# A change to a kernel

A Trainium2 kernel in Tile. Each change is traced through the code before it is run; then its result is given, and at the end why.

## The inputs

From the reference program:

~~~python
D_MODEL = 1024
BATCH = 1
SEQ = 1024
DEPTH = 1
CHUNK = 64
HEAD_DIM = 64
N_HEADS_A = 8
N_HEADS_B = 8
WIDTH_A = N_HEADS_A * HEAD_DIM
WIDTH_B = N_HEADS_B * HEAD_DIM
LEFT_CHUNKS = 8
BAND = (LEFT_CHUNKS + 1) * CHUNK
REL_CLIP = 256
N_REL = 2 * REL_CLIP + 1
SB_BLOCK = 128
D_FF = -(-8 * D_MODEL // (3 * 256)) * 256
IN_COLS = 3 * WIDTH_A + 3 * WIDTH_B + 2 * D_MODEL
DEEPNORM_ALPHA = (2 * DEPTH) ** 0.25
DEEPNORM_BETA = (8 * DEPTH) ** -0.25
LN_EPS = 1e-5
kernel_name = "hybrid_chunk_relbias_stickbreaking_deepnorm"
_drawn_inputs = setup_inputs
def setup_inputs(seed: int = 0) -> dict:
    key = jax.random.key(seed)
    ks = jax.random.split(key, 16)
    D = D_MODEL
    x = jax.random.normal(ks[0], (BATCH, SEQ, D), jnp.float32)
    w_in = jax.random.normal(ks[1], (DEPTH, D, IN_COLS), jnp.float32) * D ** -0.5
    col_scale = jnp.concatenate([
        jnp.ones((2 * WIDTH_A,)), jnp.full((WIDTH_A,), DEEPNORM_BETA),
        jnp.ones((2 * WIDTH_B,)), jnp.full((WIDTH_B,), DEEPNORM_BETA),
        jnp.ones((2 * D,))]).astype(jnp.float32)
    w_in = w_in * col_scale
    b_gate = 0.01 * jax.random.normal(ks[2], (DEPTH, 2 * D), jnp.float32)
    rel_bias = 0.1 * jax.random.normal(ks[3], (DEPTH, N_HEADS_A, N_REL), jnp.float32)
    w_proj_a = jax.random.normal(ks[4], (DEPTH, WIDTH_A, D), jnp.float32) * WIDTH_A ** -0.5
    w_proj_b = jax.random.normal(ks[5], (DEPTH, WIDTH_B, D), jnp.float32) * WIDTH_B ** -0.5
    w_out = jax.random.normal(ks[6], (DEPTH, D, D), jnp.float32) * (D ** -0.5 * DEEPNORM_BETA)
    ln1_g = 1.0 + 0.02 * jax.random.normal(ks[7], (DEPTH, D), jnp.float32)
    ln1_b = 0.02 * jax.random.normal(ks[8], (DEPTH, D), jnp.float32)
    w_ffn_in = jax.random.normal(ks[9], (DEPTH, D, 2 * D_FF), jnp.float32) * D ** -0.5
    w_ffn_out = jax.random.normal(ks[10], (DEPTH, D_FF, D), jnp.float32) * (D_FF ** -0.5 * DEEPNORM_BETA)
    ln2_g = 1.0 + 0.02 * jax.random.normal(ks[11], (DEPTH, D), jnp.float32)
    ln2_b = 0.02 * jax.random.normal(ks[12], (DEPTH, D), jnp.float32)
    return {"x": x, "w_in": w_in, "b_gate": b_gate, "rel_bias": rel_bias,
            "w_proj_a": w_proj_a, "w_proj_b": w_proj_b, "w_out": w_out,
            "ln1_g": ln1_g, "ln1_b": ln1_b, "w_ffn_in": w_ffn_in,
            "w_ffn_out": w_ffn_out, "ln2_g": ln2_g, "ln2_b": ln2_b}
def setup_inputs(seed=0):
    import zlib
    import numpy as np
    out = dict(_drawn_inputs(seed))
    spreads = {}
    factors = {'b_gate': 64.0,
     'rel_bias': 8.0,
     'w_proj_a': 3.309,
     'ln1_g': 2.749,
     'ln1_b': 2.86,
     'ln2_g': 7.991,
     'ln2_b': 8.159}
    for name, (base, spread) in spreads.items():
        noise = np.random.default_rng([zlib.crc32(name.encode()), seed]).standard_normal(out[name].shape)
        drawn = base * np.exp(spread * noise) if base else spread * noise
        out[name] = __import__('jax').numpy.asarray(drawn.astype(out[name].dtype))
    for name, factor in factors.items():
        out[name] = (out[name] * factor).astype(out[name].dtype)
    return out
~~~

## The kernel

This version passes the check below.

~~~python
from contextlib import ExitStack
import numpy as np
import concourse.bacc as _bacc
import concourse.bass as bass
import concourse.tile as tile
from concourse import bass_utils, mybir
from concourse.masks import make_identity
from concourse._compat import with_exitstack
F32 = mybir.dt.float32
F32R = mybir.dt.float32r
BF16 = mybir.dt.bfloat16
AF = mybir.ActivationFunctionType
ALU = mybir.AluOpType
PSUM = bass.MemoryType.PSUM
DRAM = bass.MemoryType.DRAM
P = 128
S = 1024
D = 1024
KT = D // P
DH = 64
N_PAIR = 4
N_REL = 513
D_FF = 2816
NF = D_FF // P
FG = 2
ALPHA = 2.0 ** 0.25
EPS = 1e-5
BIG = 1e30
HW = 512
BUFS = dict(xt=16, qs=3, kh=3, kl=2, v=6, bw=6, kp=3, pt=3, yt=1, wr=2, wh=3, wl=3)
@with_exitstack
def hybrid_trunk_kernel(ctx: ExitStack, tc, x, w_in, b_gate, rel_bias, w_proj_a,
                        w_proj_b, w_out, ln1_g, ln1_b, w_ffn_in, w_ffn_out,
                        ln2_g, ln2_b, out):
    nc = tc.nc
    big = ctx.enter_context(tc.tile_pool(name="big", bufs=1))
    cst = ctx.enter_context(tc.tile_pool(name="cst", bufs=1))
    sml = ctx.enter_context(tc.tile_pool(name="sml", bufs=4))
    ps = ctx.enter_context(tc.tile_pool(name="ps", bufs=1, space=PSUM))
    dr = ctx.enter_context(tc.tile_pool(name="dr", bufs=1, space=DRAM))
    def slot(tag, name, dtype=F32):
        return big.tile([P, 1024], dtype, tag=tag, name=name, bufs=BUFS[tag])
    PSB = dict(mm=2, sc=3, tr=2, pv=1)
    def bank(tag, name):
        return ps.tile([P, HW], F32, tag=tag, name=name, bufs=PSB[tag])
    ident = cst.tile([P, P], F32, name="ident")
    make_identity(nc, ident)
    identb = cst.tile([P, P], BF16, name="identb")
    make_identity(nc, identb)
    maskb = cst.tile([P, P], BF16, name="maskb")
    nc.gpsimd.memset(maskb, 0.0)
    nc.gpsimd.affine_select(maskb, maskb, pattern=[[1, P]], compare_op=ALU.is_gt,
                            fill=-BIG, base=0, channel_multiplier=-1)
    neghalf = cst.tile([P, 1], F32, name="neghalf")
    nc.gpsimd.memset(neghalf, -0.5)
    xh = [slot("xt", f"xh{k}", F32R) for k in range(KT)]
    xl = [slot("xt", f"xl{k}", F32R) for k in range(KT)]
    def split_psum(dst_h, dst_l, src):
        nc.scalar.copy(dst_h, src)
        nc.vector.tensor_tensor(dst_l, src, dst_h.bitcast(F32), ALU.subtract)
    def load_w(pieces, name, hi_eng, tags=("wh", "wl")):
        raw = slot("wr", f"wr_{name}")
        hi = slot(tags[0], f"wh_{name}", F32R)
        lo = slot(tags[1], f"wl_{name}", F32R)
        for off, n, src in pieces:
            dst = raw[:, off:off + n]
            if len(src.shape) == 3:
                dst = dst.rearrange("p (k c) -> p k c", k=src.shape[1])
            nc.sync.dma_start(dst, src)
        if hi_eng is nc.scalar:
            nc.scalar.copy(hi, raw)
        else:
            hi_eng.tensor_copy(hi, raw)
        nc.vector.tensor_tensor(lo, raw, hi.bitcast(F32), ALU.subtract)
        return hi, lo
    def w_cols(w, c0, n=P):
        return w[:, c0:c0 + n].rearrange("(k p) c -> p k c", p=P)
    xraw = []
    for t in range(KT):
        xr = slot("bw", f"xraw{t}")
        nc.sync.dma_start(xr, x[t * P:(t + 1) * P, :])
        xraw.append(xr)
        if t % 4 == 3:
            hf = t // 4
            for k in range(KT):
                tp = bank("tr", f"xt_ps{hf}_{k}")
                for j in range(4):
                    nc.tensor.transpose(tp[:, j * P:(j + 1) * P],
                                        xraw[4 * hf + j][:, k * P:(k + 1) * P], ident)
                cs = slice(hf * HW, (hf + 1) * HW)
                split_psum(xh[k][:, cs], xl[k][:, cs], tp)
    rel_sb = slot("kp", "rel_sb")[0:8, 0:896]
    rel_in = slot("kp", "rel_in")[0:8, 0:N_REL]
    nc.sync.dma_start(rel_in, rel_bias)
    nc.vector.tensor_copy(rel_sb[:, 383:896], rel_in[:, ::-1])
    nc.vector.tensor_copy(rel_sb[:, 0:383], rel_in[:, 512:513].to_broadcast([8, 383]))
    rel_dr = dr.tile([8, 896], F32, name="rel_dr")
    nc.sync.dma_start(rel_dr, rel_sb)
    bg_in = slot("pt", "bg_in")[0:16, 0:P]
    nc.sync.dma_start(bg_in, b_gate.rearrange("(c p) -> c p", p=P))
    bg = cst.tile([P, 16], F32, name="bg")
    bg_ps = bank("tr", "bg_ps")
    nc.tensor.transpose(bg_ps[:, 0:16], bg_in, ident[0:16, 0:16])
    nc.vector.tensor_copy(bg, bg_ps[:, 0:16])
    def mm3(acc, pairs):
        n = len(pairs)
        i = 0
        for lh, ll, rh, rl in pairs:
            nc.tensor.matmul(acc, lh, rh, start=(i == 0), stop=False)
            nc.tensor.matmul(acc, lh, rl, start=False, stop=False)
            i += 1
            nc.tensor.matmul(acc, ll, rh, start=False, stop=(i == n))
    def project_v(base, grp):
        w = []
        for j in range(2):
            src = w_in[j * HW:(j + 1) * HW, base + grp * 256:base + (grp + 1) * 256]
            w.append(load_w([(0, 1024, src.rearrange("(k p) c -> p k c", p=P))],
                            f"v{base}_{grp}_{j}", nc.gpsimd))
        vs = [slot("v", f"v{base}_{grp}_{h}", F32R).rearrange("p (t c) -> p t c", t=8)
              for h in range(4)]
        for tt in range(0, 8, 2):
            acc = bank("mm", f"vps{base}_{grp}_{tt}")
            for u in range(2):
                ts_ = slice((tt + u) * P, (tt + u + 1) * P)
                pr = []
                for k in range(KT):
                    cs = slice((k % 4) * 256, (k % 4 + 1) * 256)
                    pr.append((xh[k][:, ts_], xl[k][:, ts_], w[k // 4][0][:, cs], w[k // 4][1][:, cs]))
                mm3(acc[:, u * 256:(u + 1) * 256], pr)
            a3 = acc.rearrange("p (t c) -> p t c", t=2)
            for h in range(4):
                split_psum(vs[h][:, tt:tt + 2, 0:DH], vs[h][:, tt:tt + 2, DH:P],
                           a3[:, :, h * DH:(h + 1) * DH])
        return vs
    def project_qk(base, pair, sgn):
        qs = [slot("qs", f"qs{base}_{pair}_{h}", F32R) for h in range(2)]
        kh = [slot("kh", f"kh{base}_{pair}_{h}", F32R) for h in range(2)]
        kl = slot("kl", f"kl{base}_{pair}", F32R)
        scale = 0.125 * sgn
        for which in range(2):
            c0 = base + which * 512 + pair * P
            wh, wl = load_w([(0, 1024, w_cols(w_in, c0))], f"qk{c0}", nc.gpsimd)
            for hf in range(2):
                cs = slice(hf * HW, (hf + 1) * HW)
                acc = bank("mm", f"qkps{c0}_{hf}")
                mm3(acc, [(wh[:, k * P:(k + 1) * P], wl[:, k * P:(k + 1) * P],
                           xh[k][:, cs], xl[k][:, cs]) for k in range(KT)])
                for h in range(2):
                    r = slice(h * DH, (h + 1) * DH)
                    o = slice((1 - h) * DH, (2 - h) * DH)
                    if which == 0:
                        nc.scalar.activation(qs[h][r, cs], acc[r], AF.Copy, scale=scale)
                        nc.vector.scalar_tensor_tensor(
                            qs[h][o, cs], acc[r], scale, qs[h][r, cs].bitcast(F32),
                            ALU.mult, ALU.subtract)
                    else:
                        nc.scalar.copy(kh[h][r, cs], acc[r])
                        nc.scalar.copy(kh[h][o, cs], acc[r])
                        nc.vector.tensor_tensor(kl[r, cs], acc[r],
                                                kh[h][r, cs].bitcast(F32), ALU.subtract)
        return qs, kh, kl
    def scores(name, qs, kh, kl, h, b, c0, n, masked):
        r = slice(h * DH, (h + 1) * DH)
        qsl = slice(b * P, (b + 1) * P)
        ksl = slice(b * P + c0, b * P + c0 + n)
        sc = bank("sc", name)
        nc.tensor.matmul(sc[:, 0:n], qs[:, qsl], kh[:, ksl], start=True, stop=False)
        if masked:
            nc.tensor.matmul(sc[:, 0:P], identb, maskb, start=False, stop=False)
        nc.tensor.matmul(sc[:, 0:n], qs[r, qsl], kl[r, ksl], start=False, stop=True)
        return sc
    def weigh_values(name, wt, g, reach, v, yt, h):
        pv = bank("pv", f"pv_{name}")
        first = True
        q0 = 4 * g
        kbs = [kb for kb in range(q0, 8)]
        kbs.sort(key=lambda kb: (not (kb - reach <= q0 and kb >= q0 + 3), kb))
        for i, kb in enumerate(kbs):
            lo_q = max(q0, kb - reach)
            hi_q = min(q0 + 3, kb)
            n = (hi_q - lo_q + 1) * P
            tp = bank("tr", f"tp_{name}_{kb}")
            for qb in range(lo_q, hi_q + 1):
                nc.tensor.transpose(tp[:, (qb - lo_q) * P:(qb - lo_q + 1) * P],
                                    wt[qb - q0][:, (kb - qb) * P:(kb - qb + 1) * P], ident)
            pt = slot("pt", f"pt_{name}_{kb}", F32R)
            split_psum(pt[:, 0:n], pt[:, HW:HW + n], tp[:, 0:n])
            cs = slice((lo_q - q0) * P, (lo_q - q0) * P + n)
            last = i == len(kbs) - 1
            mms = [(pv[:, cs], v[:, kb, :], pt[:, 0:n]),
                   (pv[0:DH, cs], v[:, kb, 0:DH], pt[:, HW:HW + n])]
            for u, (o_, l_, r_) in enumerate(mms[::-1] if last else mms):
                nc.tensor.matmul(o_, l_, r_, start=first, stop=(last and u == 1))
                first = False
        r = slice(h * DH, (h + 1) * DH)
        gs = slice(g * HW, (g + 1) * HW)
        nc.scalar.copy(yt[r, gs], pv[DH:P])
        nc.vector.tensor_tensor(yt[r, gs], pv[0:DH], yt[r, gs], ALU.add)
    def attend_a(head, h, qs, kh, kl, v, yt):
        braw = slot("kp", f"braw{head}")
        src = rel_dr[head:head + 1, 0:640]
        nc.sync.dma_start(braw[:, 0:640],
                          bass.AP(tensor=src.tensor, offset=src.offset, ap=[[1, P], [1, 640]]))
        bias = slot("kp", f"bias{head}")
        nc.scalar.activation(bias[:, 0:640], braw[:, 0:640][:, ::-1],
                             AF.Copy, scale=-1.0)
        nc.gpsimd.memset(bias[0:DH, 576:640], BIG)
        nc.gpsimd.memset(bias[DH:P, 0:DH], BIG)
        for g in range(2):
            wt = []
            for b in range(4 * g, 4 * g + 4):
                nm = f"a{head}_{b}"
                w = min(5, 8 - b) * P
                s = slot("bw", f"s_{nm}")
                st = sml.tile([P, 4], F32, name=f"st_{nm}", tag="st", bufs=8)
                cuts = [(0, 320), (320, 320)] if w == 640 else [(0, w)]
                for i, (c0, n) in enumerate(cuts):
                    sc = scores(f"sc_{nm}_{i}", qs, kh, kl, h, b, c0, n, False)
                    nc.vector.tensor_tensor_reduce(
                        out=s[:, c0:c0 + n], in0=sc[:, 0:n], in1=bias[:, c0:c0 + n],
                        op0=ALU.add, op1=ALU.min, scale=1.0,
                        scalar=(3.0e38 if i == 0 else st[:, 0:1]), accum_out=st[:, i:i + 1])
                m = len(cuts) - 1
                nc.scalar.activation(s[:, 0:w], s[:, 0:w], AF.Exp, bias=st[:, m:m + 1],
                                     scale=-1.0, accum_out=st[:, 2:3])
                nc.vector.reciprocal(st[:, 3:4], st[:, 2:3])
                nc.vector.tensor_scalar(s[:, 0:w], s[:, 0:w], st[:, 3:4], None, ALU.mult)
                wt.append(s)
            weigh_values(f"a{head}_{g}", wt, g, 4, v, yt, h)
    def attend_b(head, h, qs, kh, kl, v, yt):
        for g in range(2):
            wt = []
            for b in range(4 * g, 4 * g + 4):
                nm = f"b{head}_{b}"
                w = (8 - b) * P
                be = slot("bw", f"be_{nm}")
                kp = slot("kp", f"kp_{nm}")
                for c0 in range(0, w, HW):
                    n = min(HW, w - c0)
                    sc = scores(f"sc_{nm}_{c0}", qs, kh, kl, h, b, c0, n, c0 == 0)
                    nc.scalar.activation(kp[:, c0:c0 + n], sc[:, 0:n], AF.Sigmoid, scale=-1.0)
                    nc.scalar.activation(be[:, c0:c0 + n], sc[:, 0:n], AF.Sigmoid)
                nc.vector.tensor_tensor_scan(kp[:, 0:w - 1], kp[:, 0:w - 1], kp[:, 0:w - 1],
                                             1.0, ALU.mult, ALU.bypass)
                nc.vector.tensor_tensor(be[:, 1:w], be[:, 1:w], kp[:, 0:w - 1], ALU.mult)
                wt.append(be)
            weigh_values(f"b{head}_{g}", wt, g, 8, v, yt, h)
    y_dr = [dr.tile([P, 1024], F32, name=f"y_dr{i}") for i in range(8)]
    for br in range(2):
        base = br * 1536
        vs = None
        for pair in range(N_PAIR):
            if pair % 2 == 0:
                vs = project_v(base + 1024, pair // 2)
            qs, kh, kl = project_qk(base, pair, -1.0 if br == 0 else 1.0)
            yt = slot("yt", f"yt{br}_{pair}")
            for h in range(2):
                (attend_a, attend_b)[br](2 * pair + h, h, qs[h], kh[h], kl,
                                         vs[(pair % 2) * 2 + h], yt)
            nc.sync.dma_start(y_dr[br * 4 + pair], yt)
    gtag = ["v", "v", "v", "v", "qs", "kh", "kl", "v", "v", "qs", "qs", "kh", "kh", "kl",
            "yt", "pt"]
    gates = []
    for c in range(8):
        for br in range(2):
            i = 2 * c + br
            c0 = 3072 + br * 1024 + c * P
            wh, wl = load_w([(0, 1024, w_cols(w_in, c0))], f"g{c0}", nc.gpsimd)
            gt = slot(gtag[i], f"gate{i}")
            for hf in range(2):
                cs = slice(hf * HW, (hf + 1) * HW)
                acc = bank("mm", f"gps{i}_{hf}")
                mm3(acc, [(wh[:, k * P:(k + 1) * P], wl[:, k * P:(k + 1) * P],
                           xh[k][:, cs], xl[k][:, cs]) for k in range(KT)])
                col = br * 8 + c
                nc.scalar.activation(gt[:, cs], acc, AF.Sigmoid, bias=bg[:, col:col + 1])
            gates.append(gt)
    ytag = ["bw"] * 6 + ["kp"] * 2 + ["xt"] * 8
    yh, yl = [], []
    for i in range(8):
        raw = slot("wr", f"yraw{i}")
        nc.sync.dma_start(raw, y_dr[i])
        hi = slot(ytag[2 * i], f"yh{i}", F32R)
        lo = slot(ytag[2 * i + 1], f"yl{i}", F32R)
        nc.scalar.copy(hi, raw)
        nc.vector.tensor_tensor(lo, raw, hi.bitcast(F32), ALU.subtract)
        yh.append(hi)
        yl.append(lo)
    mtag = ["xt"] * 8 + gtag[:8]
    mh, ml = [], []
    for c in range(8):
        src = [w.rearrange("(k p) c -> p k c", p=P)[:, :, c * P:(c + 1) * P]
               for w in (w_proj_a, w_proj_b)]
        wh, wl = load_w([(0, 512, src[0]), (512, 512, src[1])], f"y{c}", nc.gpsimd)
        hi = slot(mtag[2 * c], f"mh{c}", F32R)
        lo = slot(mtag[2 * c + 1], f"ml{c}", F32R)
        for hf in range(2):
            cs = slice(hf * HW, (hf + 1) * HW)
            g2 = []
            for br in range(2):
                acc = bank("sc", f"yps{c}_{hf}_{br}")
                mm3(acc, [(wh[:, k * P:(k + 1) * P], wl[:, k * P:(k + 1) * P],
                           yh[k][:, cs], yl[k][:, cs]) for k in range(4 * br, 4 * br + 4)])
                g = gates[2 * c + br][:, cs]
                nc.vector.tensor_tensor(g, acc, g, ALU.mult)
                g2.append(g)
            nc.gpsimd.tensor_tensor(g2[0], g2[0], g2[1], ALU.add)
            nc.scalar.copy(hi[:, cs], g2[0])
            nc.vector.tensor_tensor(lo[:, cs], g2[0], hi[:, cs].bitcast(F32), ALU.subtract)
        mh.append(hi)
        ml.append(lo)
    def bcast(src, name):
        t = slot("pt", name)
        nc.sync.dma_start(t, bass.AP(tensor=src.tensor, offset=src.offset, ap=[[0, P], [1, D]]))
        return t
    def layer_norm(t, g, b, name):
        st = sml.tile([P, 12], F32, name=f"bn_{name}", tag="bn")
        mv = sml.tile([P, 3], F32, name=f"mv_{name}", tag="mv")
        for hf in range(2):
            nc.vector.bn_stats(st[:, 6 * hf:6 * hf + 6], t[:, hf * HW:(hf + 1) * HW])
        nc.vector.bn_aggr(mv[:, 0:2], st)
        nc.vector.tensor_scalar(mv[:, 2:3], mv[:, 1:2], EPS, None, ALU.add)
        nc.gpsimd.tensor_tensor(mv[:, 2:3], mv[:, 2:3], neghalf, ALU.pow)
        nc.vector.scalar_tensor_tensor(t, t, mv[:, 0:1], g, ALU.subtract, ALU.mult)
        nc.vector.scalar_tensor_tensor(t, t, mv[:, 2:3], b, ALU.mult, ALU.add)
    acc_t = []
    for tt in range(8):
        a = slot(gtag[8 + tt], f"acc{tt}")
        nc.sync.dma_start(a, x[tt * P:(tt + 1) * P, :])
        acc_t.append(a)
    g1 = bcast(ln1_g, "ln1g")
    b1 = bcast(ln1_b, "ln1b")
    x1h, x1l = [None] * 8, [None] * 8
    wo_tags = [[("bw", "bw")] * 3 + [("kp", "kp")], [("xt", "xt")] * 4]
    x1tag = [("bw", "bw")] * 3 + [("kp", "kp")] + [("xt", "xt")] * 4
    for half_k in range(2):
        wo = [load_w([(0, 1024, w_out[(4 * half_k + j) * P:(4 * half_k + j + 1) * P, :])],
                     f"o{half_k}_{j}", nc.scalar, wo_tags[half_k][j]) for j in range(4)]
        for tt in range(8):
            ts_ = slice(tt * P, (tt + 1) * P)
            for hf in range(2):
                cs = slice(hf * HW, (hf + 1) * HW)
                acc = bank("mm" if hf == 0 else "sc", f"ops{half_k}_{tt}_{hf}")
                mm3(acc, [(mh[4 * half_k + j][:, ts_], ml[4 * half_k + j][:, ts_],
                           wo[j][0][:, cs], wo[j][1][:, cs]) for j in range(4)])
                nc.vector.scalar_tensor_tensor(
                    acc_t[tt][:, cs], acc_t[tt][:, cs], ALPHA if half_k == 0 else 1.0, acc,
                    ALU.mult, ALU.add)
            if half_k == 1:
                layer_norm(acc_t[tt], g1, b1, f"1_{tt}")
                if tt % 4 == 3:
                    hf = tt // 4
                    cs = slice(hf * HW, (hf + 1) * HW)
                    for k in range(KT):
                        if hf == 0:
                            x1h[k] = slot(x1tag[k][0], f"x1h{k}", F32R)
                            x1l[k] = slot(x1tag[k][1], f"x1l{k}", F32R)
                        tp = bank("tr", f"x1ps{hf}_{k}")
                        for j in range(4):
                            nc.tensor.transpose(tp[:, j * P:(j + 1) * P],
                                                acc_t[4 * hf + j][:, k * P:(k + 1) * P], ident)
                        split_psum(x1h[k][:, cs], x1l[k][:, cs], tp)
    g2_ = bcast(ln2_g, "ln2g")
    b2_ = bcast(ln2_b, "ln2b")
    htag = mtag[8:]
    for gi in range(NF // FG):
        hh, hl, wo = [], [], []
        for j in range(FG):
            f = gi * FG + j
            w_gu = [load_w([(0, 1024, w_cols(w_ffn_in, u * D_FF + f * P))], f"f{u}_{f}",
                           nc.scalar) for u in range(2)]
            hi = slot(htag[(4 * gi + 2 * j) % 8], f"hh{f}", F32R)
            lo = slot(htag[(4 * gi + 2 * j + 1) % 8], f"hl{f}", F32R)
            for hf in range(2):
                cs = slice(hf * HW, (hf + 1) * HW)
                pg = []
                for u in range(2):
                    acc = bank("sc", f"gu{f}_{hf}_{u}")
                    wh, wl = w_gu[u]
                    mm3(acc, [(wh[:, k * P:(k + 1) * P], wl[:, k * P:(k + 1) * P],
                               x1h[k][:, cs], x1l[k][:, cs]) for k in range(KT)])
                    pg.append(acc)
                tmp = slot("kp", f"h{f}_{hf}")[:, 0:HW]
                nc.scalar.activation(tmp, pg[0], AF.Silu)
                nc.vector.tensor_tensor(tmp, pg[1], tmp, ALU.mult)
                nc.scalar.copy(hi[:, cs], tmp)
                nc.vector.tensor_tensor(lo[:, cs], tmp, hi[:, cs].bitcast(F32), ALU.subtract)
            hh.append(hi)
            hl.append(lo)
            wo.append(load_w([(0, 1024, w_ffn_out[f * P:(f + 1) * P, :])], f"fo{f}",
                             nc.gpsimd, ("xt", "xt")))
        for tt in range(8):
            ts_ = slice(tt * P, (tt + 1) * P)
            for hf in range(2):
                cs = slice(hf * HW, (hf + 1) * HW)
                acc = bank("mm" if hf == 0 else "tr", f"fps{gi}_{tt}_{hf}")
                mm3(acc, [(hh[j][:, ts_], hl[j][:, ts_], wo[j][0][:, cs], wo[j][1][:, cs])
                          for j in range(FG)])
                if gi == 0:
                    nc.vector.scalar_tensor_tensor(acc_t[tt][:, cs], acc_t[tt][:, cs], ALPHA,
                                                   acc, ALU.mult, ALU.add)
                else:
                    nc.vector.tensor_tensor(acc_t[tt][:, cs], acc, acc_t[tt][:, cs], ALU.add)
            if gi == NF // FG - 1:
                layer_norm(acc_t[tt], g2_, b2_, f"2_{tt}")
                nc.sync.dma_start(out[tt * P:(tt + 1) * P, :], acc_t[tt])
def kernel(**inputs):
    arrs = {n: np.ascontiguousarray(np.asarray(a)) for n, a in inputs.items()}
    arrs["x"] = np.ascontiguousarray(arrs["x"][:, ::-1, :])
    nc = _bacc.Bacc("TRN2", target_bir_lowering=False, num_devices=1)
    ap = {n: nc.dram_tensor(f"in_{n}_dram", a.shape, mybir.dt.from_np(a.dtype),
                            kind="ExternalInput").ap() for n, a in arrs.items()}
    o = nc.dram_tensor("out_0_dram", arrs["x"].shape, F32, kind="ExternalOutput").ap()
    with tile.TileContext(nc) as tc:
        hybrid_trunk_kernel(tc, **{n: a[0] for n, a in ap.items()}, out=o[0])
    r = bass_utils.run_bass_kernel_spmd(
        nc, [{f"in_{n}_dram": a for n, a in arrs.items()}], core_ids=[0])
    return np.ascontiguousarray(r.results[0]["out_0_dram"][:, ::-1, :])
~~~

## The check

Each version is built for the chip and then run in the instruction-level simulator with its race detector on. The run must end, and the outputs must be finite and agree with the reference within bounds. A version can fail by a data race, a semaphore race, a deadlock, NaN or inf, wrong values, a read of memory that it has not written, or a refusal by the build. The simulator fills memory that was never written with NaN and refuses most reads of bytes that still belong to an earlier tile. Tile gives a tile its slot at its first write; tiles of one tag take their slots in the order in which the code first writes them, while other ready work may be reordered; a deadlock over slots is found when the kernel is built. The race detector takes semaphore waits and drains, with what follows from them, as order. Queue order serves between TensorE's matmuls and transposes, except in the row-tile case below; on another engine it does not order a compute instruction's write after an earlier compute instruction's read, whatever the distance. It also counts as data races, when nothing orders them, two engines on one PSUM bank and 32-partition quadrant, reads included; two matmuls from different row tiles of one tiling mode into one bank and quadrant; and two Pool instructions in which different Q7 cores both read or both write the same 16 partitions, the cores being counted from each operand's start partition. A wait on an engine's compute instruction covers its earlier compute instructions. Most reads of SBUF or PSUM bytes last written under another tensor's name are refused, padding included.

## Change 1, to the kernel above

~~~diff
--- before.py
+++ after.py
@@ -27,7 +27,8 @@
 EPS = 1e-5
 BIG = 1e30
 HW = 512
-BUFS = dict(xt=16, qs=3, kh=3, kl=2, v=6, bw=6, kp=3, pt=3, yt=1, wr=2, wh=3, wl=3)
+MPOOL = lambda c0, n: c0 > 0
+BUFS = dict(xt=16, qs=4, kh=4, kl=2, v=4, bw=6, kp=3, pt=3, yt=1, wr=2, wh=3, wl=3)
 @with_exitstack
 def hybrid_trunk_kernel(ctx: ExitStack, tc, x, w_in, b_gate, rel_bias, w_proj_a,
                         w_proj_b, w_out, ln1_g, ln1_b, w_ffn_in, w_ffn_out,
@@ -58,7 +59,7 @@
     def split_psum(dst_h, dst_l, src):
         nc.scalar.copy(dst_h, src)
         nc.vector.tensor_tensor(dst_l, src, dst_h.bitcast(F32), ALU.subtract)
-    def load_w(pieces, name, hi_eng, tags=("wh", "wl")):
+    def load_w(pieces, name, hi_eng, lo_eng, tags=("wh", "wl")):
         raw = slot("wr", f"wr_{name}")
         hi = slot(tags[0], f"wh_{name}", F32R)
         lo = slot(tags[1], f"wl_{name}", F32R)
@@ -70,25 +71,26 @@
         if hi_eng is nc.scalar:
             nc.scalar.copy(hi, raw)
         else:
-            hi_eng.tensor_copy(hi, raw)
-        nc.vector.tensor_tensor(lo, raw, hi.bitcast(F32), ALU.subtract)
+            hi_eng.tensor_scalar(hi, raw, 1.0, 0.0, ALU.mult, ALU.add)
+        lo_eng.tensor_tensor(lo, raw, hi.bitcast(F32), ALU.subtract)
         return hi, lo
     def w_cols(w, c0, n=P):
         return w[:, c0:c0 + n].rearrange("(k p) c -> p k c", p=P)
-    xraw = []
-    for t in range(KT):
-        xr = slot("bw", f"xraw{t}")
-        nc.sync.dma_start(xr, x[t * P:(t + 1) * P, :])
-        xraw.append(xr)
-        if t % 4 == 3:
-            hf = t // 4
-            for k in range(KT):
-                tp = bank("tr", f"xt_ps{hf}_{k}")
-                for j in range(4):
-                    nc.tensor.transpose(tp[:, j * P:(j + 1) * P],
-                                        xraw[4 * hf + j][:, k * P:(k + 1) * P], ident)
-                cs = slice(hf * HW, (hf + 1) * HW)
-                split_psum(xh[k][:, cs], xl[k][:, cs], tp)
+    def load_x(hf):
+        xraw = []
+        for j in range(4):
+            t = 4 * hf + j
+            xr = slot("bw", f"xraw{t}")
+            nc.sync.dma_start(xr, x[t * P:(t + 1) * P, :])
+            xraw.append(xr)
+        cs = slice(hf * HW, (hf + 1) * HW)
+        for k in range(KT):
+            tp = bank("tr", f"xt_ps{hf}_{k}")
+            for j in range(4):
+                nc.tensor.transpose(tp[:, j * P:(j + 1) * P],
+                                    xraw[j][:, k * P:(k + 1) * P], ident)
+            split_psum(xh[k][:, cs], xl[k][:, cs], tp)
+    load_x(0)
     rel_sb = slot("kp", "rel_sb")[0:8, 0:896]
     rel_in = slot("kp", "rel_in")[0:8, 0:N_REL]
     nc.sync.dma_start(rel_in, rel_bias)
@@ -110,27 +112,28 @@
             nc.tensor.matmul(acc, lh, rl, start=False, stop=False)
             i += 1
             nc.tensor.matmul(acc, ll, rh, start=False, stop=(i == n))
-    def project_v(base, grp):
-        w = []
-        for j in range(2):
-            src = w_in[j * HW:(j + 1) * HW, base + grp * 256:base + (grp + 1) * 256]
-            w.append(load_w([(0, 1024, src.rearrange("(k p) c -> p k c", p=P))],
-                            f"v{base}_{grp}_{j}", nc.gpsimd))
-        vs = [slot("v", f"v{base}_{grp}_{h}", F32R).rearrange("p (t c) -> p t c", t=8)
-              for h in range(4)]
-        for tt in range(0, 8, 2):
-            acc = bank("mm", f"vps{base}_{grp}_{tt}")
-            for u in range(2):
-                ts_ = slice((tt + u) * P, (tt + u + 1) * P)
-                pr = []
-                for k in range(KT):
-                    cs = slice((k % 4) * 256, (k % 4 + 1) * 256)
-                    pr.append((xh[k][:, ts_], xl[k][:, ts_], w[k // 4][0][:, cs], w[k // 4][1][:, cs]))
-                mm3(acc[:, u * 256:(u + 1) * 256], pr)
-            a3 = acc.rearrange("p (t c) -> p t c", t=2)
-            for h in range(4):
-                split_psum(vs[h][:, tt:tt + 2, 0:DH], vs[h][:, tt:tt + 2, DH:P],
-                           a3[:, :, h * DH:(h + 1) * DH])
+    def project_v(base, pair):
+        c0 = base + pair * P
+        wh, wl = load_w([(0, 1024, w_cols(w_in, c0))], f"v{c0}", nc.gpsimd, nc.vector)
+        if base == 1024 and pair == 0:
+            load_x(1)
+        vs = [slot("v", f"v{c0}_{h}", F32R).rearrange("p (t c) -> p t c", t=8)
+              for h in range(2)]
+        for hf in range(2):
+            cs = slice(hf * HW, (hf + 1) * HW)
+            acc = bank("mm", f"vps{c0}_{hf}")
+            mm3(acc, [(wh[:, k * P:(k + 1) * P], wl[:, k * P:(k + 1) * P],
+                       xh[k][:, cs], xl[k][:, cs]) for k in range(KT)])
+            vt = slot("pt", f"vt{c0}_{hf}")
+            nc.scalar.copy(vt[:, 0:HW], acc)
+            tp = bank("tr", f"vtp{c0}_{hf}")
+            for j in range(4):
+                nc.tensor.transpose(tp[:, j * P:(j + 1) * P], vt[:, j * P:(j + 1) * P], ident)
+            t3 = tp.rearrange("p (t c) -> p t c", t=4)
+            ts_ = slice(4 * hf, 4 * hf + 4)
+            for h in range(2):
+                split_psum(vs[h][:, ts_, 0:DH], vs[h][:, ts_, DH:P],
+                           t3[:, :, h * DH:(h + 1) * DH])
         return vs
     def project_qk(base, pair, sgn):
         qs = [slot("qs", f"qs{base}_{pair}_{h}", F32R) for h in range(2)]
@@ -139,7 +142,7 @@
         scale = 0.125 * sgn
         for which in range(2):
             c0 = base + which * 512 + pair * P
-            wh, wl = load_w([(0, 1024, w_cols(w_in, c0))], f"qk{c0}", nc.gpsimd)
+            wh, wl = load_w([(0, 1024, w_cols(w_in, c0))], f"qk{c0}", nc.gpsimd, nc.vector)
             for hf in range(2):
                 cs = slice(hf * HW, (hf + 1) * HW)
                 acc = bank("mm", f"qkps{c0}_{hf}")
@@ -174,7 +177,6 @@
         first = True
         q0 = 4 * g
         kbs = [kb for kb in range(q0, 8)]
-        kbs.sort(key=lambda kb: (not (kb - reach <= q0 and kb >= q0 + 3), kb))
         for i, kb in enumerate(kbs):
             lo_q = max(q0, kb - reach)
             hi_q = min(q0 + 3, kb)
@@ -190,7 +192,8 @@
             mms = [(pv[:, cs], v[:, kb, :], pt[:, 0:n]),
                    (pv[0:DH, cs], v[:, kb, 0:DH], pt[:, HW:HW + n])]
             for u, (o_, l_, r_) in enumerate(mms[::-1] if last else mms):
-                nc.tensor.matmul(o_, l_, r_, start=first, stop=(last and u == 1))
+                nc.tensor.matmul(o_, l_, r_, start=first, stop=(last and u == 1),
+                                 skip_group_check=True)
                 first = False
         r = slice(h * DH, (h + 1) * DH)
         gs = slice(g * HW, (g + 1) * HW)
@@ -224,7 +227,7 @@
                 nc.scalar.activation(s[:, 0:w], s[:, 0:w], AF.Exp, bias=st[:, m:m + 1],
                                      scale=-1.0, accum_out=st[:, 2:3])
                 nc.vector.reciprocal(st[:, 3:4], st[:, 2:3])
-                nc.vector.tensor_scalar(s[:, 0:w], s[:, 0:w], st[:, 3:4], None, ALU.mult)
+                nc.gpsimd.tensor_scalar(s[:, 0:w], s[:, 0:w], st[:, 3:4], 0.0, ALU.mult, ALU.add)
                 wt.append(s)
             weigh_values(f"a{head}_{g}", wt, g, 4, v, yt, h)
     def attend_b(head, h, qs, kh, kl, v, yt):
@@ -235,37 +238,52 @@
                 w = (8 - b) * P
                 be = slot("bw", f"be_{nm}")
                 kp = slot("kp", f"kp_{nm}")
-                for c0 in range(0, w, HW):
-                    n = min(HW, w - c0)
+                cuts = [(0, (4 - b) * P), ((4 - b) * P, HW)] if b < 4 else [(0, w)]
+                for c0, n in cuts:
                     sc = scores(f"sc_{nm}_{c0}", qs, kh, kl, h, b, c0, n, c0 == 0)
-                    nc.scalar.activation(kp[:, c0:c0 + n], sc[:, 0:n], AF.Sigmoid, scale=-1.0)
-                    nc.scalar.activation(be[:, c0:c0 + n], sc[:, 0:n], AF.Sigmoid)
-                nc.vector.tensor_tensor_scan(kp[:, 0:w - 1], kp[:, 0:w - 1], kp[:, 0:w - 1],
-                                             1.0, ALU.mult, ALU.bypass)
-                nc.vector.tensor_tensor(be[:, 1:w], be[:, 1:w], kp[:, 0:w - 1], ALU.mult)
+                    e = c0 + n
+                    nc.scalar.activation(kp[:, c0:e], sc[:, 0:n], AF.Sigmoid, scale=-1.0)
+                    nc.scalar.activation(be[:, c0:e], sc[:, 0:n], AF.Sigmoid)
+                    nc.vector.tensor_tensor_scan(
+                        kp[:, c0:e], kp[:, c0:e], kp[:, c0:e],
+                        1.0 if c0 == 0 else kp[:, c0 - 1:c0], ALU.mult, ALU.bypass)
+                    m0 = max(c0, 1)
+                    (nc.gpsimd if MPOOL(c0,n) else nc.vector).tensor_tensor(
+                        be[:, m0:e], be[:, m0:e], kp[:, m0 - 1:e - 1], ALU.mult)
                 wt.append(be)
             weigh_values(f"b{head}_{g}", wt, g, 8, v, yt, h)
     y_dr = [dr.tile([P, 1024], F32, name=f"y_dr{i}") for i in range(8)]
     for br in range(2):
         base = br * 1536
-        vs = None
         for pair in range(N_PAIR):
-            if pair % 2 == 0:
-                vs = project_v(base + 1024, pair // 2)
+            vs = project_v(base + 1024, pair)
             qs, kh, kl = project_qk(base, pair, -1.0 if br == 0 else 1.0)
             yt = slot("yt", f"yt{br}_{pair}")
             for h in range(2):
                 (attend_a, attend_b)[br](2 * pair + h, h, qs[h], kh[h], kl,
-                                         vs[(pair % 2) * 2 + h], yt)
+                                         vs[h], yt)
             nc.sync.dma_start(y_dr[br * 4 + pair], yt)
-    gtag = ["v", "v", "v", "v", "qs", "kh", "kl", "v", "v", "qs", "qs", "kh", "kh", "kl",
+    ytag = ["bw"] * 6 + ["kp"] * 2 + ["xt"] * 8
+    yh, yl = [], []
+    def reload_y(i):
+        raw = slot(["kp", "pt", "pt"][i % 3], f"yraw{i}")
+        nc.sync.dma_start(raw, y_dr[i])
+        hi = slot(ytag[2 * i], f"yh{i}", F32R)
+        lo = slot(ytag[2 * i + 1], f"yl{i}", F32R)
+        nc.scalar.copy(hi, raw)
+        nc.vector.tensor_tensor(lo, raw, hi.bitcast(F32), ALU.subtract)
+        yh.append(hi)
+        yl.append(lo)
+    for i in range(4):
+        reload_y(i)
+    gtag = ["v", "v", "qs", "qs", "kh", "kh", "kl", "v", "qs", "kh", "v", "qs", "kh", "kl",
             "yt", "pt"]
     gates = []
     for c in range(8):
         for br in range(2):
             i = 2 * c + br
             c0 = 3072 + br * 1024 + c * P
-            wh, wl = load_w([(0, 1024, w_cols(w_in, c0))], f"g{c0}", nc.gpsimd)
+            wh, wl = load_w([(0, 1024, w_cols(w_in, c0))], f"g{c0}", nc.scalar, nc.vector)
             gt = slot(gtag[i], f"gate{i}")
             for hf in range(2):
                 cs = slice(hf * HW, (hf + 1) * HW)
@@ -275,23 +293,14 @@
                 col = br * 8 + c
                 nc.scalar.activation(gt[:, cs], acc, AF.Sigmoid, bias=bg[:, col:col + 1])
             gates.append(gt)
-    ytag = ["bw"] * 6 + ["kp"] * 2 + ["xt"] * 8
-    yh, yl = [], []
-    for i in range(8):
-        raw = slot("wr", f"yraw{i}")
-        nc.sync.dma_start(raw, y_dr[i])
-        hi = slot(ytag[2 * i], f"yh{i}", F32R)
-        lo = slot(ytag[2 * i + 1], f"yl{i}", F32R)
-        nc.scalar.copy(hi, raw)
-        nc.vector.tensor_tensor(lo, raw, hi.bitcast(F32), ALU.subtract)
-        yh.append(hi)
-        yl.append(lo)
+    for i in range(4, 8):
+        reload_y(i)
     mtag = ["xt"] * 8 + gtag[:8]
     mh, ml = [], []
     for c in range(8):
         src = [w.rearrange("(k p) c -> p k c", p=P)[:, :, c * P:(c + 1) * P]
                for w in (w_proj_a, w_proj_b)]
-        wh, wl = load_w([(0, 512, src[0]), (512, 512, src[1])], f"y{c}", nc.gpsimd)
+        wh, wl = load_w([(0, 512, src[0]), (512, 512, src[1])], f"y{c}", nc.scalar, nc.gpsimd)
         hi = slot(mtag[2 * c], f"mh{c}", F32R)
         lo = slot(mtag[2 * c + 1], f"ml{c}", F32R)
         for hf in range(2):
@@ -335,7 +344,7 @@
     x1tag = [("bw", "bw")] * 3 + [("kp", "kp")] + [("xt", "xt")] * 4
     for half_k in range(2):
         wo = [load_w([(0, 1024, w_out[(4 * half_k + j) * P:(4 * half_k + j + 1) * P, :])],
-                     f"o{half_k}_{j}", nc.scalar, wo_tags[half_k][j]) for j in range(4)]
+                     f"o{half_k}_{j}", nc.scalar, nc.gpsimd, wo_tags[half_k][j]) for j in range(4)]
         for tt in range(8):
             ts_ = slice(tt * P, (tt + 1) * P)
             for hf in range(2):
@@ -363,14 +372,14 @@
     g2_ = bcast(ln2_g, "ln2g")
     b2_ = bcast(ln2_b, "ln2b")
     htag = mtag[8:]
-    for gi in range(NF // FG):
+    groups = [(f, f + FG) for f in range(0, NF - 4, FG)] + [(NF - 4, NF)]
+    for gi, (f0, f1) in enumerate(groups):
         hh, hl, wo = [], [], []
-        for j in range(FG):
-            f = gi * FG + j
+        for f in range(f0, f1):
             w_gu = [load_w([(0, 1024, w_cols(w_ffn_in, u * D_FF + f * P))], f"f{u}_{f}",
-                           nc.scalar) for u in range(2)]
-            hi = slot(htag[(4 * gi + 2 * j) % 8], f"hh{f}", F32R)
-            lo = slot(htag[(4 * gi + 2 * j + 1) % 8], f"hl{f}", F32R)
+                           nc.scalar, nc.gpsimd) for u in range(2)]
+            hi = slot(htag[(2 * f) % 8], f"hh{f}", F32R)
+            lo = slot(htag[(2 * f + 1) % 8], f"hl{f}", F32R)
             for hf in range(2):
                 cs = slice(hf * HW, (hf + 1) * HW)
                 pg = []
@@ -388,20 +397,20 @@
             hh.append(hi)
             hl.append(lo)
             wo.append(load_w([(0, 1024, w_ffn_out[f * P:(f + 1) * P, :])], f"fo{f}",
-                             nc.gpsimd, ("xt", "xt")))
+                             nc.scalar, nc.gpsimd, ("xt", "xt")))
         for tt in range(8):
             ts_ = slice(tt * P, (tt + 1) * P)
             for hf in range(2):
                 cs = slice(hf * HW, (hf + 1) * HW)
                 acc = bank("mm" if hf == 0 else "tr", f"fps{gi}_{tt}_{hf}")
                 mm3(acc, [(hh[j][:, ts_], hl[j][:, ts_], wo[j][0][:, cs], wo[j][1][:, cs])
-                          for j in range(FG)])
+                          for j in range(f1 - f0)])
                 if gi == 0:
                     nc.vector.scalar_tensor_tensor(acc_t[tt][:, cs], acc_t[tt][:, cs], ALPHA,
                                                    acc, ALU.mult, ALU.add)
                 else:
                     nc.vector.tensor_tensor(acc_t[tt][:, cs], acc, acc_t[tt][:, cs], ALU.add)
-            if gi == NF // FG - 1:
+            if f1 == NF:
                 layer_norm(acc_t[tt], g2_, b2_, f"2_{tt}")
                 nc.sync.dma_start(out[tt * P:(tt + 1) * P, :], acc_t[tt])
 def kernel(**inputs):
~~~

### Trace

1. Hunks in order.
- `BUFS`: qs 3→4, kh 3→4, v 6→4; `MPOOL` added.
- `load_w`: new `lo_eng`; `hi` on GpSimd by `tensor_scalar`.
- `load_x(hf)`: half 0 at the start, half 1 inside the first `project_v`; tags bw, tr, xt.
- `project_v`: per pair; mm bank, `vt` (pt), tr bank, two v tiles.
- `project_qk`: argument only.
- `weigh_values`: sort removed, `skip_group_check=True`; bank pv.
- `attend_a`: normalisation on GpSimd.
- `attend_b`: new cuts, chained scan, product on GpSimd for c0 > 0.
- `reload_y`: raw on kp/pt/pt, i = 0..3 before the gates; new `gtag`.
- Later `load_w` calls: engines only.
- FFN: `groups`, htag by f, last group of four.

2. Space. The old `BUFS` sum is 16+3+3+2+6+6+3+3+1+2+3+3 = 51; the new is 16+4+4+2+4+6+3+3+1+2+3+3 = 51. PSUM stays at 2+3+2+1 = 8 banks.

3. `load_x(1)`. Is half 1 of `xh` written before it is read? The first call has base + 1024 = 1024 and pair 0, so the condition holds once (br = 1 gives 2560). It precedes the `mm3` of hf = 1. xraw0..3 hold four bw slots, xraw4 and 5 take the last two, and xraw6 and 7 take slots freed by the half-0 transposes, which depend on nothing later.

4. `project_v`. `acc` is [128 features, 512 tokens]. Each transpose gives [tokens, features] in columns j·128, so `t3[:, j, h*64:(h+1)*64]` is head h of token block 4·hf+j, matching `vs[h][:, ts_]`. Columns c0 = 1024 + pair·128 cover heads 2·pair and 2·pair+1, and `vs[h]` is indexed accordingly. `vt[:, 0:HW]` is written before the transposes read it. Two v tiles per pair fit four slots.

5. Removed sort. Does the first matmul still serve the group? For g = 0, reach 4: kb 0 writes columns 0:128 with start, kb 1 0:256, kb 2 0:384, kb 3 and 4 0:512, kb 5 128:512, kb 6 256:512, kb 7 384:512. The Trainium skill, "PSUM — Partial Sum Buffer", states that `first_mm` clears the bits of the whole bank on the quadrants written, and that a later matmul overwrites where the bit is clear. The first matmul is `pv[:, cs]` on 128 partitions, so all four quadrants are cleared. kb 1 adds on 0:128 and overwrites 128:256, setting those bits before its 64-partition companion adds. On the last kb (7) the order is reversed: for g = 1, kbs are 4..7, and kb 7 is the first to reach columns 384:512. There the 64-partition matmul goes first, overwrites in quadrants 0–1 and sets their bits; the 128-partition one then adds in quadrants 0–1 and overwrites in quadrants 2–3, still clear. The sum is right, as M = 64 fills whole quadrants. All 512 columns are written before `pv[DH:P]` is read. `pv` has one buffer and one open group.

6. `attend_b` cuts. b = 0: (0,512),(512,512), w = 1024. b = 1: (0,384),(384,512), w = 896. b = 3: (0,128),(128,512), w = 640. b = 7: (0,128). The largest key index is b·128 + (4−b)·128 + 512 = 1024, in bounds. The mask needs n ≥ 128 at c0 = 0, which holds. The first scan now covers the full cut, so `kp[:, c0-1]` holds the running product, written by the previous scan, when it seeds the second. The product reads `kp[m0-1:e-1]`; for cut 1 that ends at c0−2, for cut 2 it starts at c0−1, all scanned values. `be[:, 0]` stays unmultiplied, as before. The GpSimd product has SBUF operands only, all starting at partition 0, so each Q7 core keeps its own 16 partitions. The code does not show whether the builder accepts a pointer as the scan's initial value.

7. GpSimd normalisation. `s` and `st[:, 3:4]` are SBUF fp32, a pointer scalar plus an immediate 0.0; s·r + 0 equals the old result. Tile tracks the reciprocal's write as a dependency. The F32R outputs of `hi` and `lo` from GpSimd read SBUF only; rounding of float32r by these GpSimd ops is a matter on which the Trainium skill does not say anything, and `lo = raw − hi` is formed from the stored `hi` in any case.

8. `reload_y` slots before the gates. i = 0: raw kp, yh0/yl0 bw. i = 1, 2: raw pt, four more bw, filling six. i = 3: raw kp, yh3 and yl3 kp: three live kp tiles in three slots, since yraw0 is released after yl0. Gate 15 then holds one pt slot.

9. After the gates. i = 4, 5: raw pt, two free slots. i = 6: raw kp, in the slot yraw3 released, beside yh3 and yl3. i = 7: raw pt, freed by yraw4. yh4..yl7 need eight xt slots, freed when the gate matmuls end; mh0..ml3 take the other eight. No gate waits on these tiles.

10. `gtag` counts: v at 0,1,7,10 (4), qs at 2,3,8,11 (4), kh at 4,5,9,12 (4), kl at 6,13 (2), yt 1, pt 1. All equal or under `BUFS`. `mtag[8:]` is v,v,qs,qs,kh,kh,kl,v. mh4/ml4 (v,v) take the slots of gates 0,1, released at c = 0. c = 5 takes qs from gates 2,3; c = 6 kh from gates 4,5; c = 7 takes kl from gate 6 and v from gate 7, released at c = 3. Each is released before it is needed.

11. `acc_t` takes qs,kh,v,qs,kh,kl,yt,pt. Totals with the m tiles: v 3+1, qs 2+2, kh 2+2, kl 1+1, exactly full. pt holds acc7, ln1g, ln1b: three; ln2g and ln2b wait for the end of the first norm, which needs no pt slot.

12. FFN. NF = 22; `range(0, 18, 2)` gives nine groups up to (16,18), then (18,22): every f once. htag index 2f mod 8: f = 18 → 4,5 (kh,kh); 19 → 6,7 (kl,v); 20 → 0,1 (v,v); 21 → 2,3 (qs,qs). The last group needs v 3, qs 2, kh 2, kl 1, just what `acc_t` leaves; each slot is freed by group (16,18) or earlier, whose matmuls need nothing from f ≥ 18. xt: x1h/x1l 4..7 hold 8, four `wo` pairs hold 8, total 16. kp: x1h3, x1l3 and one `tmp`. `f1 == NF` holds for the last group only, and ALPHA applies at gi = 0.

13. Weighing. No slot cycle, unwritten read or index fault was found, and Tile emits the semaphores. The riskiest new access is the accumulation into `pv` columns the starting matmul does not write; it is closed by `start=first` on the 128-partition `pv[:, cs]`, which clears the whole bank's bits. The remaining risk is a builder refusal of the scan seed or of the GpSimd float32r operands, which the printed lines do not decide. The version should pass.

Verdict before the run: it passes the check (chance of passing: 73 in 100).

### Result

The version passed the check.

## Why change 1 passed

A near version read memory that it had not written, or went out of bounds:

~~~text
RuntimeError: Attempt to read data for sbuf tensor xh0_86 (id: 10) accessed memory that's uninitialized
~~~

From that version to this one:

~~~diff
--- before.py
+++ after.py
@@ -116,4 +116,6 @@
         c0 = base + pair * P
         wh, wl = load_w([(0, 1024, w_cols(w_in, c0))], f"v{c0}", nc.gpsimd, nc.vector)
+        if base == 1024 and pair == 0:
+            load_x(1)
         vs = [slot("v", f"v{c0}_{h}", F32R).rearrange("p (t c) -> p t c", t=8)
               for h in range(2)]
@@ -256,6 +258,4 @@
         for pair in range(N_PAIR):
             vs = project_v(base + 1024, pair)
-            if br == 0 and pair == 0:
-                load_x(1)
             qs, kh, kl = project_qk(base, pair, -1.0 if br == 0 else 1.0)
             yt = slot("yt", f"yt{br}_{pair}")
~~~

The most fragile spot is where the second half of x is loaded. `load_x(0)` fills only columns 0:512 of `xh[k]` and `xl[k]`. The new `project_v` reads both halves: its `hf` loop passes `xh[k][:, cs]` to `mm3`, with `cs` = 512:1024 at hf = 1. The lines `if base == 1024 and pair == 0: load_x(1)` stand above that loop, so `split_psum` writes those columns before the first matmul reads them. The condition holds once, since br = 1 calls with base 2560.

The rule: Tile draws dependencies from the access history in code order, so a read traced before the write does not wait for it. The message shows the result. In the near version `load_x(1)` came after `vs = project_v(base + 1024, pair)`. The hf = 1 `mm3` of the first call then read `xh0` columns 512:1024 unwritten. The message names `xh0_86` but no instruction; the likely reader is the first matmul of that group, k = 0, whose moving operand is `rh`. The original kernel was protected because its loop wrote both halves before any projection.

The unsorted `pv` accumulation rests on the Trainium skill, "PSUM — Partial Sum Buffer": `first_mm` clears the bits of the whole bank on the written quadrants, and later matmuls overwrite where a bit is clear. On the chip: not run.

The trace in hindsight. Step 3 decided it: it asked whether half 1 of `xh` is written before it is read and closed on `load_x(1)` preceding the hf = 1 `mm3`. Step 13 ranked the `pv` accumulation as riskiest; the near version broke at step 3's place instead.

One statement rechecked, in step 5: "kb 7 is the first to reach columns 384:512" for g = 1. There kb 7 covers 0:512 and is first on 384:512, which holds; 

The result settles the doubts left in steps 6, 7 and 13: the build accepts the pointer scan seed and the GpSimd float32r outputs, and values stay within bounds in the simulator.

To carry over. When a load is split and part of it is deferred, find the first read of the deferred columns in code order, including inside helper functions, and check that the deferred call is traced before it.
